# A change to a kernel

A Trainium2 kernel in Tile for eight cores. Each change is traced through the code before it is run; then its result is given, and at the end why.

## The inputs

From the reference program:

~~~python
D_MODEL = 1024
BATCH = 1
SEQ = 256
DEPTH = 1
HEAD_DIM = 64
H_SB = 6
H_MOBA = 5
H_DSA = 5
W_SB = H_SB * HEAD_DIM
W_MOBA = H_MOBA * HEAD_DIM
W_DSA = H_DSA * HEAD_DIM
MOBA_BLOCK = 256
MOBA_TOPK = 3
MOBA_Q_CHUNK = 64
DSA_TOPK_MAX = 256
IDX_HEADS = 8
IDX_DIM = 64
Q_BLOCK = 128
D_FF = -(-8 * D_MODEL // (3 * 256)) * 256
N_BRANCH = 3
D_IN = 3 * W_SB + 3 * W_MOBA + 3 * W_DSA + IDX_HEADS * IDX_DIM + IDX_DIM + IDX_HEADS + N_BRANCH * D_MODEL
RMS_EPS = 1e-6
NEG_BIG = -1e30
ALIBI_HEADS = H_MOBA + H_DSA
kernel_name = "hybrid_sb_moba_dsa_adaln_sandwich"
_drawn_inputs = setup_float32
def setup_float32(seed: int = 0) -> dict:
    key = jax.random.key(0)
    ks = jax.random.split(key, 16)
    nrm = lambda k, shape, s: jax.random.normal(k, shape, jnp.float32) * s
    L, D = DEPTH, D_MODEL
    return {
        "x": nrm(ks[0], (BATCH, SEQ, D), 1.0),
        "c": nrm(ks[1], (BATCH, D), 1.0),
        "w_ada": nrm(ks[2], (L, D, 6 * D), 0.5 * D ** -0.5),
        "b_ada": nrm(ks[3], (L, 6 * D), 0.01),
        "g_pre_mix": 1.0 + nrm(ks[4], (L, D), 0.02),
        "g_post_mix": 1.0 + nrm(ks[5], (L, D), 0.02),
        "w_in": nrm(ks[6], (L, D, D_IN), D ** -0.5),
        "b_gate": nrm(ks[7], (L, N_BRANCH * D), 0.01),
        "w_proj_sb": nrm(ks[8], (L, W_SB, D), W_SB ** -0.5),
        "w_proj_moba": nrm(ks[9], (L, W_MOBA, D), W_MOBA ** -0.5),
        "w_proj_dsa": nrm(ks[10], (L, W_DSA, D), W_DSA ** -0.5),
        "w_o": nrm(ks[11], (L, D, D), D ** -0.5),
        "g_pre_ffn": 1.0 + nrm(ks[12], (L, D), 0.02),
        "g_post_ffn": 1.0 + nrm(ks[13], (L, D), 0.02),
        "w_up": nrm(ks[14], (L, D, 2 * D_FF), D ** -0.5),
        "w_down": nrm(ks[15], (L, D_FF, D), D_FF ** -0.5),
    }
def setup_float32(seed=0):
    import zlib
    import numpy as np
    out = dict(_drawn_inputs(seed))
    spreads = {}
    factors = {'b_ada': 2.875,
     'g_pre_mix': 2.873,
     'g_post_mix': 8.0,
     'b_gate': 21.505,
     'g_pre_ffn': 22.579,
     'g_post_ffn': 33.176}
    for name, (base, spread) in spreads.items():
        noise = np.random.default_rng([zlib.crc32(name.encode()), seed]).standard_normal(out[name].shape)
        drawn = base * np.exp(spread * noise) if base else spread * noise
        out[name] = __import__('jax').numpy.asarray(drawn.astype(out[name].dtype))
    for name, factor in factors.items():
        out[name] = (out[name] * factor).astype(out[name].dtype)
    return out
def setup_inputs():
    return {k: jnp.asarray(v).astype(jnp.bfloat16) for k, v in setup_float32(0).items()}
~~~

## The kernel

This version passes the check below.

~~~python
import numpy as np
from concourse import mybir
import concourse.bass as bass
A = mybir.AluOpType
F = mybir.ActivationFunctionType
X = mybir.AxisListType.X
BF = mybir.dt.bfloat16
F32 = mybir.dt.float32
G8 = [list(range(8))]
ALL = ("core_a", "core_b", "hbm")
NEG = -1e30
def input_shard_spec():
    return {
        "c": (None, ALL),
        "w_ada": (None, ALL, None),
        "w_proj_sb": (None, None, ALL),
        "w_proj_moba": (None, None, ALL),
        "w_proj_dsa": (None, None, ALL),
        "w_o": (None, ALL, None),
        "w_down": (None, ALL, None),
    }
def _consts():
    import ml_dtypes
    bf = ml_dtypes.bfloat16
    q = np.arange(256)[:, None]
    k = np.arange(256)[None, :]
    strict = np.where(k < q, 0.0, 1.0)
    causal = np.where(k <= q, 0.0, 1.0)
    sl = (2.0 ** (-8.0 * np.arange(1, 11) / 10)).astype(np.float32)
    per = np.zeros(16, np.float32)
    per[6:11] = sl[0::2]
    per[11:16] = sl[1::2]
    al = np.zeros((32, 768), np.float32)
    r = per.copy()
    for i in range(3):
        p = r.astype(bf).astype(np.float32)
        al[i, 0:512] = np.repeat(p, 32)
        r = r - p
    al[0:3, 512:768] = np.arange(256, dtype=np.float32)[None]
    rep = NEG * np.tile(np.eye(32, dtype=np.float32), (1, 4))
    shared = np.concatenate([al, rep], 1)
    return np.concatenate([strict, causal, np.tile(shared, (8, 1))], 1).astype(np.float32).astype(bf)
def kernel(tc, ins, outs):
    with tc.manual_schedule():
        _body(tc, ins, outs)
def _body(tc, ins, outs):
    nc = tc.nc
    V, S, T, P = nc.vector, nc.scalar, nc.tensor, nc.gpsimd
    consts_d = nc.inline_tensor(_consts(), name="constsc")
    w_in = ins["w_in"][0]
    SYNC = mybir.DependencyInfo(mybir.DependencyClass.Sync, mybir.DependencyReason.DATA)
    def after(inst, on):
        tc.add_manual_dep(inst.ins, on.ins.name, SYNC, reason="pace")
    with tc.sbuf_pool(name="sb", bufs=1) as sb, tc.psum_pool(name="ps", bufs=1) as psp:
        n = [0]
        def t(shape, dt=F32, name=None):
            n[0] += 1
            return sb.tile(shape, dt, name=name or f"t{n[0]}")
        B = [psp.tile([128, 512], F32, name=f"bank{i}") for i in range(8)]
        x = t([128, 2, 1024], BF, "x")
        cc_ = t([128, 1], BF, "cc_")
        wa = t([128, 2048], BF, "wa")
        xo = t([128, 256], BF, "xo")
        wixk = t([128, 8, 72], BF, "wixk")
        wixq = t([128, 8, 512], BF, "wixq")
        prmA = t([56, 128], BF, "prmA")
        prmB = t([27, 128], BF, "prmB")
        cst = t([32, 1408], BF, "cst")
        mk = cst[:, 0:512].rearrange("p (a k) -> p a k", a=2)
        alib = cst[0:3, 512:1280]
        rep = cst[:, 1280:1408]
        msel = t([32, 256], BF, "msel")
        wqkv = t([128, 8, 384], BF, "wqkv")
        wg = t([128, 8, 3, 128], BF, "wg")
        wp = t([128, 8, 128], BF, "wp")
        wo = t([128, 1024], BF, "wo")
        wa2 = t([128, 4096], BF, "wa2")
        wup = t([128, 8, 2, 352], BF, "wup")
        wd = t([128, 3, 1024], BF, "wd")
        wz = t([128, 512], BF, "wz")
        idf = t([128, 128], F32, "idf")
        idb = t([128, 128], BF, "idb")
        onesf = t([128, 256], F32, "onesf")
        eps = t([128, 1], F32, "eps")
        G4 = t([128, 128], F32, "G4")
        repT = t([128, 32], F32, "repT")
        modp = t([128, 16], F32, "modp")
        modall = t([128, 8, 16], F32, "modall")
        modp2 = [t([128, 16], F32, f"modp2{i}") for i in range(2)]
        modall2 = [t([128, 8, 16], F32, f"modall2{i}") for i in range(2)]
        kixo = t([128, 32], F32, "kixo")
        kix = t([128, 8, 32], F32, "kix")
        ko = t([128, 256], BF, "ko")
        kall = t([128, 8, 256], BF, "kall")
        vo = t([128, 256], BF, "vo")
        vall = t([128, 8, 256], BF, "vall")
        qs = t([128, 8, 2, 32], BF, "qs")
        qall = t([128, 8, 64], BF, "qall")
        oT = [t([128, 4, 32], BF, f"oT{i}") for i in range(2)]
        oall = [t([128, 4, 8, 32], BF, f"oall{i}") for i in range(2)]
        yp = [t([128, 8, 32, 4], BF, f"yp{i}") for i in range(2)]
        yr = [t([128, 8, 128], BF, f"yr{i}") for i in range(2)]
        h2 = [t([128, 4, 32], BF, f"h2{i}") for i in range(2)]
        h2all = [t([128, 4, 8, 32], BF, f"h2all{i}") for i in range(2)]
        zp = [t([128, 8, 32, 4], BF, f"zp{i}") for i in range(2)]
        zr = [t([128, 8, 128], BF, f"zr{i}") for i in range(2)]
        fo = t([128, 256], BF, "fo")
        foall = t([128, 8, 256], BF, "foall")
        def load(out, in_, on=None):
            d = nc.sync.dma_start(out=out, in_=in_)
            if on is not None:
                after(d, on)
            return d
        xsrc = ins["x"][0].rearrange("(t p) d -> p t d", p=128)
        wqix = w_in[:, 3072:3584].rearrange("(k p) n -> p k n", p=128)
        load(x[:, 0, :], xsrc[:, 0, :])
        nc.scalar.dma_start(out=cc_[:], in_=ins["c"][0].rearrange("(p o) -> p o", o=1))
        load(x[:, 1, :], xsrc[:, 1, :])
        pid = nc.sync.partition_id()
        load(xo[:], ins["x"][0, bass.ds(pid * 32, 32), :].rearrange("r (a c) -> (r a) c", a=4))
        for i in range(2):
            nc.scalar.dma_start(out=wa[:, 1024 * i:1024 * i + 1024], in_=ins["w_ada"][0, :, 1024 * i:1024 * i + 1024])
        S.preload_act_table_set("natural_log_exp_and_others")
        load(prmA[0:48, :], ins["b_ada"][0].rearrange("(r p) -> r p", p=128))
        load(prmA[48:56, :], ins["g_pre_mix"][0].rearrange("(r p) -> r p", p=128))
        load(wixk[:], w_in[:, 3584:3656].rearrange("(k p) n -> p k n", p=128))
        load(wixq[:, 0:2, :], wqix[:, 0:2, :])
        V.memset(wz[:], 0.0)
        P.memset(eps[:], 1e-6)
        P.memset(idf[:], 1.0)
        P.affine_select(out=idf[:], in_=idf[:], pattern=[[1, 128]], compare_op=A.is_equal, fill=0.0, base=0, channel_multiplier=-1)
        P.tensor_copy(idb[:], idf[:])
        P.memset(G4[:], 1.0)
        g4 = G4[:].rearrange("p (g a) -> p g a", a=4)
        P.affine_select(out=g4, in_=g4, pattern=[[-4, 32], [0, 4]], compare_op=A.is_ge, fill=0.0, base=0, channel_multiplier=1)
        P.affine_select(out=g4, in_=g4, pattern=[[4, 32], [0, 4]], compare_op=A.is_ge, fill=0.0, base=3, channel_multiplier=-1)
        P.memset(onesf[:], 1.0)
        P.memset(qs[:], 0.0)
        def warm(k, b=7):
            for _ in range(k):
                T.matmul(B[b][:], wz[:, 0:128], wz[:], start=True, stop=True)
        with tc.collective(
            replica_groups=G8, sems=16,
            shared_outs=[modall[:], modall2[0][:], modall2[1][:], kix[:], kall[:], vall[:], qall[:], oall[0][:], oall[1][:], yr[0][:], yr[1][:], h2all[0][:], h2all[1][:], zr[0][:], zr[1][:], foall[:]],
        ) as cc:
            ns = [0]
            def send(*pairs, **kw):
                i = ns[0]
                ns[0] += 1
                inc = 0
                for dst, src, kw in pairs:
                    inc += cc.remote_dma_broadcast_einops(dst, src, remote_sem=cc.sems[i], **kw)
                cc.wait_inc(cc.sems[i], inc, acquire=[p[0] for p in pairs])
            AG2 = dict(repeat="R p f -> S p R f")
            AG3 = dict(repeat="R p c f -> S p c R f")
            A2A = dict(rearrange="R p S f -> S p R f")
            warm(9)
            e = t([128, 1])
            S.activation(e[:], cc_[:], F.Exp, scale=-1.0)
            ss = t([128, 2])
            ssb = t([128, 2])
            sq = t([128, 1024])
            sq2 = t([128, 1024])
            S.activation(sq[:], x[:, 0, :], F.Square, accum_out=ss[:, 0:1])
            S.activation(sq[:, 0:512], x[:, 1, 0:512], F.Square, accum_out=ssb[:, 0:1])
            V.tensor_scalar(out=e[:], in0=e[:], scalar1=1.0, scalar2=None, op0=A.add)
            V.reciprocal(e[:], e[:])
            ca = t([128, 1])
            V.tensor_tensor(out=ca[:], in0=e[:], in1=cc_[:], op=A.mult)
            chl = t([128, 2], BF)
            V.tensor_copy(chl[:, 0:1], ca[:])
            V.tensor_tensor(out=chl[:, 1:2], in0=ca[:], in1=chl[:, 0:1], op=A.subtract)
            V.scalar_tensor_tensor(out=sq2[:, 0:512], in0=x[:, 1, 512:1024], scalar=1.0, in1=x[:, 1, 512:1024], op0=A.mult, op1=A.mult, accum_out=ssb[:, 1:2])
            V.tensor_tensor(out=ss[:, 1:2], in0=ssb[:, 0:1], in1=ssb[:, 1:2], op=A.add)
            sso = t([128, 1])
            V.scalar_tensor_tensor(out=sq2[:, 512:768], in0=xo[:], scalar=1.0, in1=xo[:], op0=A.mult, op1=A.mult, accum_out=sso[:])
            rst = t([128, 2])
            S.activation(rst[:], ss[:], F.Ln, scale=1.0 / 1024, bias=eps[:])
            S.activation(rst[:], rst[:], F.Exp, scale=-0.5)
            D = t([128, 3, 2, 128], BF, "D")
            def diag_hi(i, r):
                S.activation(D[:, i, 0, :], idf[:], F.Copy, scale=r)
            def diag_lo(i, r):
                return V.scalar_tensor_tensor(out=D[:, i, 1, :], in0=idf[:], scalar=r, in1=D[:, i, 0, :], op0=A.mult, op1=A.subtract)
            diag_hi(1, rst[:, 1:2])
            pm = B[4]
            for j in range(16):
                T.matmul(pm[:, 2 * j:2 * j + 2], wa[:, 128 * j:128 * j + 128], chl[:], start=True, stop=True)
            T.matmul(B[5][:, 0:1], G4[:], sso[:], start=True, stop=True)
            warm(2)
            rso = t([128, 1])
            S.activation(rso[:], B[5][:, 0:1], F.Ln, scale=1.0 / 1024, bias=eps[:])
            S.activation(rso[:], rso[:], F.Exp, scale=-0.5)
            diag_hi(2, rso[:])
            modi = V.tensor_reduce(out=modp[:], in_=pm[:, 0:32].rearrange("p (j two) -> p j two", two=2), axis=X, op=A.add)
            V.tensor_scalar(out=D[:, 0, 0, :], in0=idb[:], scalar1=rst[:, 0:1], scalar2=None, op0=A.mult)
            send((modall[:], modp[:], AG2))
            lo0 = diag_lo(0, rst[:, 0:1])
            diag_lo(2, rso[:])
            diag_lo(1, rst[:, 1:2])
            V.tensor_reduce(out=repT[:], in_=idf[:].rearrange("p (m q) -> p q m", m=4), axis=X, op=A.add)
            load(wixq[:, 2:4, :], wqix[:, 2:4, :], lo0)
            load(wixq[:, 4:8, :], wqix[:, 4:8, :])
            load(prmB[24:27, :], ins["b_gate"][0].rearrange("(b r) -> b r", b=3)[:, bass.ds(pid * 128, 128)])
            for i, nm in enumerate(["g_post_mix", "g_pre_ffn", "g_post_ffn"]):
                load(prmB[8 * i:8 * i + 8, :], ins[nm][0].rearrange("(r p) -> r p", p=128))
            load(cst[:], consts_d[bass.ds(pid * 32, 32), :])
            def xt(tt, j0, j1):
                for j in range(j0, j1):
                    o = (j % 2) * 256 + tt * 128
                    for hl in range(2):
                        T.matmul(B[j // 2][:, o:o + 128], x[:, tt, 128 * j:128 * j + 128], D[:, tt, hl, :], start=(hl == 0), stop=(hl == 1))
            xt(0, 0, 8)
            prmT = t([128, 83], F32, "prmT")
            T.matmul(B[5][:, 128:184], prmA[:], idb[0:56, 0:56], start=True, stop=True)
            S.copy(prmT[:, 0:56], B[5][:, 128:184])
            for j in range(2):
                for hl in range(2):
                    T.matmul(B[6][:, 128 * j:128 * j + 128], xo[:, 128 * j:128 * j + 128], D[:, 2, hl, :], start=(hl == 0), stop=(hl == 1))
            xt(1, 0, 8)
            warm(3)
            m16 = t([128, 16], F32, "m16")
            V.tensor_reduce(out=m16[:], in_=modall[:].rearrange("p r f -> p f r"), axis=X, op=A.add)
            V.tensor_tensor(out=m16[:], in0=m16[:], in1=prmT[:, 0:16], op=A.add)
            a1 = t([128, 8], F32, "a1")
            V.scalar_tensor_tensor(out=a1[:], in0=m16[:, 8:16], scalar=1.0, in1=prmT[:, 48:56], op0=A.add, op1=A.mult)
            def ja(ap):
                return ap.rearrange("p (a j) -> p j a", j=2)
            ho = t([128, 8, 32], F32, "ho")
            V.tensor_tensor(out=ho[:].rearrange("p (j a) r -> p j r a", j=2), in0=B[6][:, 0:256].rearrange("p (j r a) -> p j r a", j=2, a=4), in1=ja(a1[:]).unsqueeze(2).broadcast_to([128, 2, 32, 4]), op=A.mult)
            V.tensor_tensor(out=ho[:].rearrange("p (j a) r -> p j a r", j=2), in0=ho[:].rearrange("p (j a) r -> p j a r", j=2), in1=ja(m16[:, 0:8]).unsqueeze(3).broadcast_to([128, 2, 4, 32]), op=A.add)
            hown = t([128, 8, 2, 32], BF, "hown")
            V.tensor_copy(hown[:, :, 0, :], ho[:])
            V.tensor_tensor(out=hown[:, :, 1, :], in0=ho[:], in1=hown[:, :, 0, :], op=A.subtract)
            hT = t([128, 8, 256], BF, "hT")
            def hchunk(j, eng):
                src = B[j // 2][:, (j % 2) * 256:(j % 2) * 256 + 256]
                if eng is S:
                    return S.activation(hT[:, j, :], src, F.Identity, scale=a1[:, j:j + 1], bias=m16[:, j:j + 1])
                return V.tensor_scalar(out=hT[:, j, :], in0=src, scalar1=a1[:, j:j + 1], scalar2=m16[:, j:j + 1], op0=A.mult, op1=A.add)
            for j in range(6):
                hch = hchunk(j, S)
            hchunk(6, V)
            korder = [2 * a + j for j in range(2) for a in range(4)]
            for i, k in enumerate(korder):
                for d in range(2):
                    T.matmul(B[4][64 * d:64 * d + 64, 0:64], wixk[:, k, 0:64], hown[:, i, :, :].rearrange("p a b -> p (a b)"), start=(i == 0), stop=(i == 7), tile_position=(0, 64 * d))
            kixi = V.tensor_reduce(out=kixo[:], in_=B[4][:, 0:64].rearrange("p (a b) -> p b a", a=2), axis=X, op=A.add)
            send((kix[:], kixo[:], AG2))
            hchunk(7, V)
            for i, k in enumerate(korder):
                for a in range(2):
                    T.matmul(B[5][0:32, 64:72], hown[:, i, a, :], wixk[:, k, 64:72], start=(i == 0 and a == 0), stop=(i == 7 and a == 1))
            w32 = t([32, 8], F32, "w32")
            S.copy(w32[:], B[5][0:32, 64:72])
            for m in range(4):
                for i, k in enumerate(korder):
                    T.matmul(B[6][:, 64 * m:64 + 64 * m], wixq[:, k, 128 * m:128 * m + 128], hown[:, i, :, :].rearrange("p a b -> p (a b)"), start=(i == 0), stop=(i == 7))
            qix = t([128, 4, 32], F32, "qix")
            V.tensor_reduce(out=qix[:], in_=B[6][:, 0:256].rearrange("p (m a b) -> p m b a", m=4, a=2), axis=X, op=A.add)
            for m in range(4):
                T.matmul(B[5][32 * m:32 * m + 32, 128:130], idf[0:32, 0:32], w32[:, 2 * m:2 * m + 2], start=True, stop=True, tile_position=(0, 32 * m))
            wv = t([128, 2], F32, "wv")
            S.copy(wv[:], B[5][:, 128:130])
            lw = t([128, 2, 32], F32, "lw")
            for par in range(2):
                V.tensor_scalar(out=lw[:, par, :], in0=repT[:], scalar1=wv[:, par:par + 1], scalar2=None, op0=A.mult)
            T.matmul(B[7][:, 0:27], prmB[:], idb[0:27, 0:27], start=True, stop=True)
            S.copy(prmT[:, 56:83], B[7][:, 0:27])
            for j in range(3):
                for i in range(2):
                    h = pid * 2 + i
                    ge6 = h >= 6
                    ge11 = h >= 11
                    base = h * 64 + ge6 * 768 + ge11 * 640
                    step = 384 - ge6 * 64
                    load(wqkv[:, :, j * 128 + i * 64: j * 128 + i * 64 + 64],
                         w_in[:, bass.ds(base + step * j, 64)].rearrange("(k p) n -> p k n", p=128), kixi if (i, j) == (0, 1) else None)
            wada2 = ins["w_ada"][0, :, 2048:6144]
            def load_wg(b, on=None):
                load(wg[:, :, b, :], w_in[:, bass.ds(pid * 128 + (3656 + 1024 * b), 128)].rearrange("(k p) n -> p k n", p=128), on)
            load_wg(0)
            load(wa2[:, 0:1024], wada2[:, 0:1024])
            kixf = kix[:].rearrange("p r f -> p (r f)")
            pl = [B[4][:, 0:256], B[5][:, 0:256]]
            for m in range(4):
                for par in range(2):
                    T.matmul(pl[par][32 * m:32 * m + 32, :], qix[64 * par:64 * par + 64, m, :], kixf[64 * par:64 * par + 64, :], start=True, stop=True, tile_position=(64 * par, 32 * m))
            warm(2)
            rl = t([128, 2, 256], F32, "rl")
            S.activation(rl[:, 0, :], pl[0], F.Relu)
            V.tensor_scalar(out=rl[:, 1, :], in0=pl[1], scalar1=0.0, scalar2=None, op0=A.max)
            for par in range(2):
                T.matmul(B[6][0:32, 0:256], lw[:, par, :], rl[:, par, :], start=(par == 0), stop=(par == 1))
            work = t([32, 256], F32, "work")
            V.scalar_tensor_tensor(out=work[:], in0=mk[:, 1, :], scalar=NEG, in1=B[6][0:32, 0:256], op0=A.mult, op1=A.add)
            m8 = t([32, 8], F32, "m8")
            def top_a():
                V.max(out=m8[:], in_=work[:])
            def top_b():
                return V.match_replace(out=work[:], in_to_replace=m8[:], in_values=work[:], imm_value=-3e38)
            for j in range(2):
                for k in range(8):
                    T.matmul(B[j][:, 0:256], wqkv[:, k, 128 * j:128 * j + 128], hT[:, k, :], start=(k == 0), stop=(k == 7))
            for tt in range(2):
                for k in range(8):
                    T.matmul(B[2][:, 128 * tt:128 * tt + 128], hT[:, k, 128 * tt:128 * tt + 128], wqkv[:, k, 256:384], start=(k == 0), stop=(k == 7))
            for i in range(2):
                S.activation(qs[64 * i:64 * i + 64, :, i, :], B[0][64 * i:64 * i + 64, 0:256].rearrange("p (s f) -> p s f", s=8), F.Copy, scale=0.125)
            S.copy(ko[:], B[1][:, 0:256])
            send((qall[:], qs[:].rearrange("p s i f -> p s (i f)"), A2A), (kall[:], ko[:], AG2))
            S.preload_act_table_set("softplus")
            vi = S.copy(vo[:], B[2][:, 0:256])
            send((vall[:], vo[:], AG2))
            for _ in range(6):
                top_a()
                top_b()
            kx = alib[:, 512:768]
            msk = [mk[:, 0, :], mk[:, 1, :], msel[:]]
            sc = [B[3][:, 0:256], B[4][:, 0:256], B[5][:, 0:256], B[6][:, 0:256]]
            def scores(t4):
                first = True
                if t4 > 0:
                    T.matmul(sc[t4], alib[:, 128 * t4:128 * t4 + 128], kx, start=True, stop=False)
                    first = False
                for j in range(4):
                    h = 4 * t4 + j
                    R, i = h // 2, h % 2
                    T.matmul(sc[t4][32 * j:32 * j + 32, :], qall[:, R, 32 * i:32 * i + 32], kall[:, R, :], start=first, stop=False, tile_position=(0, 32 * j))
            def masks(t4, parts):
                for j0, j1, m in parts:
                    T.matmul(sc[t4][32 * j0:32 * j1, :], rep[:, 32 * j0:32 * j1], msk[m], start=False, stop=True, tile_position=(0, 32 * j0))
            pt = [t([128, 256], BF, f"p{i}") for i in range(4)]
            PT = [t([128, 2, 128], BF, f"PT{i}") for i in range(4)]
            ptb = [B[0][:, 0:256], B[1][:, 0:256], B[0][:, 256:512], B[1][:, 256:512]]
            po = [B[2][:, 256:384], B[3][:, 256:384]]
            li = t([128, 4], F32, "li")
            nm = t([128, 4], F32, "nm")
            dg = t([128, 4, 128], BF, "dg")
            P.memset(li[0:64, 1:2], 1.0)
            def smax(t4, r0):
                V.tensor_reduce(out=nm[r0:128, t4:t4 + 1], in_=sc[t4][r0:128, :], axis=X, op=A.max, negate=True)
            def sexp(t4, r0):
                S.activation(pt[t4][r0:128, :], sc[t4][r0:128, :], F.Exp, bias=nm[r0:128, t4:t4 + 1], accum_out=li[r0:128, t4:t4 + 1])
            def sdiag(t4):
                V.reciprocal(li[:, t4:t4 + 1], li[:, t4:t4 + 1])
                V.tensor_scalar(out=dg[:, t4, :], in0=idb[:], scalar1=li[:, t4:t4 + 1], scalar2=None, op0=A.mult)
            def ptmm(t4):
                m = idb[:] if t4 == 0 else dg[:, t4, :]
                for kb in range(2):
                    T.matmul(ptb[t4][:, 128 * kb:128 * kb + 128], pt[t4][:, 128 * kb:128 * kb + 128], m, start=True, stop=True)
            def ptcopy(t4, eng):
                o = PT[t4][:].rearrange("p a b -> p (a b)")
                if eng is S:
                    S.copy(o, ptb[t4])
                else:
                    V.tensor_copy(o, ptb[t4])
            def pvmm(t4):
                for j in range(4):
                    h = 4 * t4 + j
                    R, i = h // 2, h % 2
                    for kb in range(2):
                        c0 = 128 * kb + 64 * i
                        T.matmul(po[t4 // 2][64 * i:64 * i + 64, 32 * (R % 4):32 * (R % 4) + 32], vall[:, R, c0:c0 + 64], PT[t4][:, kb, 32 * j:32 * j + 32], start=(kb == 0), stop=(kb == 1), tile_position=(0, 64 * i))
            hb = t([128, 3], F32, "hb")
            P.tensor_scalar(out=hb[:], in0=prmT[:, 80:83], scalar1=0.5, scalar2=None, op0=A.mult)
            gt = t([128, 3, 256], F32, "gt")
            pgs = [B[7][:, 0:256], B[1][:, 256:512], B[2][:, 0:256]]
            def gate(b):
                for k in range(8):
                    T.matmul(pgs[b], wg[:, k, b, :], hT[:, k, :], start=(k == 0), stop=(k == 7))
            def gtanh(b):
                S.activation(gt[:, b, :], pgs[b], F.Tanh, bias=hb[:, b:b + 1], scale=0.5)
            load_wg(1, vi)
            load_wg(2)
            load(wp[:, 0:3, :], ins["w_proj_sb"][0].rearrange("(k p) n -> p k n", p=128))
            load(wp[:, 3:5, :], ins["w_proj_moba"][0, 0:256].rearrange("(k p) n -> p k n", p=128))
            load(wp[0:64, 5, :], ins["w_proj_moba"][0, 256:320])
            load(wp[64:128, 5, :], ins["w_proj_dsa"][0, 0:64])
            load(wp[:, 6:8, :], ins["w_proj_dsa"][0, 64:320].rearrange("(k p) n -> p k n", p=128))
            load(wo[:], ins["w_o"][0])
            load(wa2[:, 1024:2048], wada2[:, 1024:2048])
            gate(0)
            scores(0)
            masks(0, [(0, 4, 0)])
            scores(1)
            masks(1, [(0, 2, 0), (2, 4, 1)])
            scores(2)
            scores(3)
            masks(2, [(0, 3, 1)])
            sp = [t([128, 256], F32, f"sp{i}") for i in range(2)]
            zc = [t([128, 256], F32, f"zc{i}") for i in range(2)]
            rc = [t([128, 256], F32, f"rc{i}") for i in range(2)]
            S.activation(sp[0][:], sc[0], F.Softplus)
            S.activation(sp[1][0:64, :], sc[1][0:64, :], F.Softplus)
            S.copy(zc[0][:], sc[0])
            S.copy(zc[1][0:64, :], sc[1][0:64, :])
            S.preload_act_table_set("exp_and_others")
            def scan(i, r1):
                V.tensor_tensor_scan(out=rc[i][0:r1, ::-1], data0=onesf[0:r1, :], data1=sp[i][0:r1, ::-1], initial=0.0, op0=A.mult, op1=A.add)
            def subz(i, r1):
                P.tensor_tensor(out=rc[i][0:r1, :], in0=zc[i][0:r1, :], in1=rc[i][0:r1, :], op=A.subtract)
            top_a()
            scan(0, 128)
            subz(0, 128)
            top_b()
            top_a()
            scan(1, 64)
            subz(1, 64)
            top_b()
            V.scalar_tensor_tensor(out=msel[:], in0=work[:], scalar=-2e38, in1=mk[:, 1, :], op0=A.is_gt, op1=A.max)
            smax(1, 64)
            gate(1)
            gtanh(0)
            S.activation(pt[0][:], rc[0][:], F.Exp)
            S.activation(pt[1][0:64, :], rc[1][0:64, :], F.Exp)
            ptmm(0)
            ptcopy(0, S)
            pvmm(0)
            gtanh(1)
            masks(2, [(3, 4, 2)])
            masks(3, [(0, 4, 2)])
            gate(2)
            sexp(1, 64)
            smax(2, 0)
            smax(3, 0)
            sexp(2, 0)
            sdiag(1)
            sexp(3, 0)
            sdiag(2)
            ptmm(1)
            ptcopy(1, S)
            ptmm(2)
            sdiag(3)
            ptcopy(2, S)
            pvmm(1)
            ptmm(3)
            pvmm(2)
            ptcopy(3, V)
            S.copy(oT[0][:].rearrange("p a b -> p (a b)"), po[0])
            send((oall[0][:], oT[0][:], AG3))
            pvmm(3)
            o2 = V.tensor_copy(oT[1][:].rearrange("p a b -> p (a b)"), po[1])
            send((oall[1][:], oT[1][:], AG3))
            gtanh(2)
            S.preload_act_table_set("natural_log_exp_and_others")
            def mod_part(bank, i):
                for j in range(16):
                    T.matmul(bank[:, 2 * j:2 * j + 2], wa2[:, 128 * (16 * i + j):128 * (16 * i + j) + 128], chl[:], start=True, stop=True)
                V.tensor_reduce(out=modp2[i][:], in_=bank[:, 0:32].rearrange("p (j two) -> p j two", two=2), axis=X, op=A.add)
                send((modall2[i][:], modp2[i][:], AG2))
            m32 = t([128, 32], F32, "m32")
            m32t = t([128, 4, 16], F32, "m32t")
            vec = t([128, 3, 8], F32, "vec")
            bc = t([128, 3, 2, 32, 4], F32, "bc")
            row = t([128, 3, 256], F32, "row")
            def mod_sum(i):
                a_ = modall2[i]
                m_ = m32[:, 16 * i:16 * i + 16]
                P.tensor_tensor(out=m32t[:], in0=a_[:, 0:4, :], in1=a_[:, 4:8, :], op=A.add)
                P.tensor_tensor(out=m32t[:, 0:2, :], in0=m32t[:, 0:2, :], in1=m32t[:, 2:4, :], op=A.add)
                P.tensor_tensor(out=m_, in0=m32t[:, 0, :], in1=m32t[:, 1, :], op=A.add)
                P.tensor_tensor(out=m_, in0=m_, in1=prmT[:, 16 + 16 * i:32 + 16 * i], op=A.add)
            def rowbc(v_):
                for j in range(2):
                    P.tensor_copy(bc[:, v_, j, :, :], ja(vec[:, v_, :])[:, j, :].unsqueeze(1).broadcast_to([128, 32, 4]))
            def rowvec(v_, bank, eng=S):
                for j in range(2):
                    T.matmul(bank[:, 128 * j:128 * j + 128], bc[:, v_, j, :, :].rearrange("p r a -> p (r a)"), idf[:], start=True, stop=True)
                if eng is S:
                    S.copy(row[:, v_, :], bank[:, 0:256])
                else:
                    V.tensor_copy(row[:, v_, :], bank[:, 0:256])
            mod_part(B[0], 0)
            mod_sum(0)
            P.tensor_tensor(out=vec[:, 0, :], in0=m32[:, 0:8], in1=prmT[:, 56:64], op=A.mult)
            rowbc(0)
            def load_up(g, kh, on=None):
                load(wup[:, 4 * kh:4 * kh + 4, g, :], ins["w_up"][0, 512 * kh:512 * kh + 512, bass.ds(pid * 352 + g * 2816, 352)].rearrange("(k p) n -> p k n", p=128), on)
            load(wa2[:, 2048:4096], wada2[:, 2048:4096], o2)
            load_up(0, 0)
            load_up(0, 1)
            groups = [
                [(0, 0, 128), (1, 0, 128), (2, 0, 128)],
                [(3, 0, 128), (4, 0, 128), (5, 0, 64)],
                [(5, 64, 128), (6, 0, 128), (7, 0, 128)],
            ]
            pb = [B[1][:, 0:256], B[5][:, 0:256], B[6][:, 0:256]]
            def proj(b, i):
                c, r0, r1 = groups[b][i]
                T.matmul(pb[b], wp[r0:r1, c, :], oall[c // 4][r0:r1, c % 4, :, :].rearrange("p r f -> p (r f)"), start=(i == 0), stop=(i == 2))
            mg = [t([128, 256], BF, f"mg{b}") for b in range(3)]
            mt = [t([128, 256], BF, f"mt{b}") for b in range(3)]
            for i in range(3):
                proj(0, i)
            V.scalar_tensor_tensor(out=mg[0][:], in0=gt[:, 0, :], scalar=1.0, in1=pb[0], op0=A.add, op1=A.mult)
            proj(1, 0)
            warm(1)
            proj(1, 1)
            proj(1, 2)
            for i in range(3):
                proj(2, i)
            V.scalar_tensor_tensor(out=mt[1][:], in0=gt[:, 1, :], scalar=1.0, in1=pb[1], op0=A.add, op1=A.mult)
            V.scalar_tensor_tensor(out=mt[2][:], in0=gt[:, 2, :], scalar=1.0, in1=pb[2], op0=A.add, op1=A.mult)
            V.tensor_tensor(out=mg[1][:], in0=mt[1][:], in1=mg[0][:], op=A.add)
            V.tensor_tensor(out=mg[2][:], in0=mt[2][:], in1=mg[1][:], op=A.add)
            def evac(src, dst, a, scale, eng):
                out = dst[:, :, :, a]
                in_ = src.rearrange("p (s r) -> p s r", s=8)
                if eng is S:
                    return S.activation(out, in_, F.Copy, scale=scale)
                return V.tensor_scalar(out=out, in0=in_, scalar1=scale, scalar2=None, op0=A.mult)
            warm(3)
            yb = [0, 2, 3, 4, 1, 5, 6, 7]
            for j in range(2):
                for a in range(4):
                    c = 2 * a + j
                    py = B[yb[4 * j + a]][:, 0:256]
                    T.matmul(py, wo[:, 128 * c:128 * c + 128], mg[2][:], start=True, stop=True)
                    ye = evac(py, yp[j], a, 0.5, S if a % 2 == 0 else V)
                send((yr[j][:], yp[j][:].rearrange("p s r a -> p s (r a)"), A2A))
            load_up(1, 0, ye)
            load_up(1, 1)
            rowvec(0, B[0])
            mod_part(B[2], 1)
            mod_sum(1)
            P.tensor_scalar(out=vec[:, 1, :], in0=m32[:, 16:24], scalar1=1.0, scalar2=None, op0=A.add)
            P.tensor_tensor(out=vec[:, 1, :], in0=vec[:, 1, :], in1=prmT[:, 64:72], op=A.mult)
            rowbc(1)
            P.tensor_tensor(out=vec[:, 2, :], in0=m32[:, 24:32], in1=prmT[:, 72:80], op=A.mult)
            rowbc(2)
            warm(3)
            scr = t([128, 256], F32, "scr")
            scr2 = t([128, 256], F32, "scr2")
            def rstd(cols, dst):
                for i, ap in enumerate(cols):
                    T.matmul(dst, G4[:], ap, start=(i == 0), stop=(i == len(cols) - 1))
                r = t([128, 1])
                S.activation(r[:], dst, F.Ln, scale=1.0 / 1024, bias=eps[:])
                S.activation(r[:], r[:], F.Exp, scale=-0.5)
                return r
            def normed_add(src, ys, gg, base, out, slot):
                q2 = t([128, 2])
                u = t([128, 256])
                for j in range(2):
                    y = ys[j][:, 0:128]
                    for R in range(8):
                        T.matmul(y, src[j][:, R, :], idb[:], start=(R == 0), stop=(R == 7))
                    S.activation(scr[:, 128 * j:128 * j + 128], y, F.Square, accum_out=q2[:, j:j + 1])
                    V.tensor_tensor(out=u[:, 128 * j:128 * j + 128], in0=y, in1=gg[:, 128 * j:128 * j + 128], op=A.mult)
                r = rstd([q2[:, 0:1], q2[:, 1:2]], slot)
                return V.scalar_tensor_tensor(out=out, in0=u[:], scalar=r[:], in1=base, op0=A.mult, op1=A.add)
            x1 = t([128, 256], F32, "x1")
            normed_add(yr, [B[3], B[4]], row[:, 0, :], xo[:], x1[:], B[1][:, 0:1])
            q2 = t([128, 2])
            S.activation(scr[:, 0:128], x1[:, 0:128], F.Square, accum_out=q2[:, 0:1])
            V.scalar_tensor_tensor(out=scr2[:, 0:128], in0=x1[:, 128:256], scalar=1.0, in1=x1[:, 128:256], op0=A.mult, op1=A.mult, accum_out=q2[:, 1:2])
            rowvec(1, B[0], V)
            r2 = rstd([q2[:, 0:1], q2[:, 1:2]], B[5][:, 4:5])
            warm(3)
            h2t = t([128, 256], BF, "h2t")
            for j in range(2):
                V.scalar_tensor_tensor(out=h2t[:, 128 * j:128 * j + 128], in0=x1[:, 128 * j:128 * j + 128], scalar=r2[:], in1=row[:, 1, 128 * j:128 * j + 128], op0=A.mult, op1=A.mult)
            S.preload_act_table_set("silu_and_others")
            for j in range(2):
                hp = B[5 + j][:, 256:384]
                T.matmul(hp, h2t[:, 128 * j:128 * j + 128], idb[:], start=True, stop=True)
                h2i = V.tensor_tensor(out=h2[j][:], in0=hp.rearrange("p (r a) -> p a r", a=4), in1=ja(m32[:, 8:16])[:, j, :].unsqueeze(2).broadcast_to([128, 4, 32]), op=A.add)
                send((h2all[j][:], h2[j][:], dict(repeat="R p a f -> S p a R f")))
            load(wd[:, 0:2, :], ins["w_down"][0, 0:256].rearrange("(k p) n -> p k n", p=128), h2i)
            load(wd[0:96, 2, :], ins["w_down"][0, 256:352])
            warm(4)
            at = t([128, 3, 256], BF, "at")
            th = t([128, 3, 256], F32, "th")
            ub = [[B[0][:, 0:256], B[1][:, 0:256]], [B[5][:, 0:256], B[6][:, 0:256]], [B[2][:, 0:256], B[3][:, 0:256]]]
            def up(j, m, g):
                M = 128 if m < 2 else 96
                for a in range(4):
                    T.matmul(ub[m][g][0:M, :], wup[:, 2 * a + j, g, 128 * m:128 * m + M], h2all[j][:, a, :, :].rearrange("p r f -> p (r f)"), start=(j == 0 and a == 0), stop=(j == 1 and a == 3))
            for m in range(3):
                for g in range(2):
                    up(0, m, g)
            for m in range(3):
                M = 128 if m < 2 else 96
                for g in range(2):
                    up(1, m, g)
                S.activation(th[0:M, m, :], ub[m][0][0:M, :], F.Silu)
                V.tensor_tensor(out=at[0:M, m, :], in0=ub[m][1][0:M, :], in1=th[0:M, m, :], op=A.mult)
            zs = [4, 7, 0, 1, 5, 6, 2, 3]
            def down(i, ms):
                c = 2 * (i % 4) + i // 4
                for m in ms:
                    M = 128 if m < 2 else 96
                    T.matmul(B[zs[i]][:, 0:256], wd[0:M, m, 128 * c:128 * c + 128], at[0:M, m, :], start=(m == 0), stop=(m == 2))
            for i in range(4):
                down(i, (0, 1))
            for i in range(8):
                down(i, (2,) if i < 4 else (0, 1, 2))
                evac(B[zs[i]][:, 0:256], zp[i // 4], i % 4, 1.0, S if i % 2 == 0 else V)
                if i % 4 == 3:
                    send((zr[i // 4][:], zp[i // 4][:].rearrange("p s r a -> p s (r a)"), A2A))
            S.preload_act_table_set("natural_log_exp_and_others")
            rowvec(2, B[4])
            warm(3, 7)
            normed_add(zr, [B[0], B[1]], row[:, 2, :], x1[:], fo[:], B[5][:, 8:9])
            for i in range(2):
                send((foall[64 * i:64 * i + 64], fo[64 * i:64 * i + 64, :], AG2))
        osrc = outs[0][0].rearrange("(R r) (a c) -> (r a) R c", r=32, a=4)
        nc.sync.dma_start(out=osrc[0:64], in_=foall[0:64])
        nc.scalar.dma_start(out=osrc[64:128], in_=foall[64:128])
~~~

## The check

Each version is built for the chip and then run in the instruction-level simulator with its race detector on. The run must end, and the outputs must be finite and agree with the reference within bounds. A version can fail by a data race, a semaphore race, a deadlock, NaN or inf, wrong values, a read of memory that it has not written, or a refusal by the build. The simulator fills memory that was never written with NaN and refuses most reads of bytes that still belong to an earlier tile. Tile gives a tile its slot at its first write; tiles of one tag take their slots in the order in which the code first writes them, while other ready work may be reordered; a deadlock over slots is found when the kernel is built.

## Change 1, to the kernel above

~~~diff
--- before.py
+++ after.py
@@ -114,13 +114,13 @@
         xsrc = ins["x"][0].rearrange("(t p) d -> p t d", p=128)
         wqix = w_in[:, 3072:3584].rearrange("(k p) n -> p k n", p=128)
         load(x[:, 0, :], xsrc[:, 0, :])
-        nc.scalar.dma_start(out=cc_[:], in_=ins["c"][0].rearrange("(p o) -> p o", o=1))
+        S.preload_act_table_set("natural_log_exp_and_others")
+        P.dma_start(out=cc_[:], in_=ins["c"][0].rearrange("(p o) -> p o", o=1))
         load(x[:, 1, :], xsrc[:, 1, :])
+        P.dma_start(out=wa[:, 0:1024], in_=ins["w_ada"][0, :, 0:1024])
         pid = nc.sync.partition_id()
         load(xo[:], ins["x"][0, bass.ds(pid * 32, 32), :].rearrange("r (a c) -> (r a) c", a=4))
-        for i in range(2):
-            nc.scalar.dma_start(out=wa[:, 1024 * i:1024 * i + 1024], in_=ins["w_ada"][0, :, 1024 * i:1024 * i + 1024])
-        S.preload_act_table_set("natural_log_exp_and_others")
+        load(wa[:, 1024:2048], ins["w_ada"][0, :, 1024:2048])
         load(prmA[0:48, :], ins["b_ada"][0].rearrange("(r p) -> r p", p=128))
         load(prmA[48:56, :], ins["g_pre_mix"][0].rearrange("(r p) -> r p", p=128))
         load(wixk[:], w_in[:, 3584:3656].rearrange("(k p) n -> p k n", p=128))
@@ -175,30 +175,30 @@
             sso = t([128, 1])
             V.scalar_tensor_tensor(out=sq2[:, 512:768], in0=xo[:], scalar=1.0, in1=xo[:], op0=A.mult, op1=A.mult, accum_out=sso[:])
             rst = t([128, 2])
+            rso = t([128, 1])
+            D = t([128, 3, 2, 128], BF, "D")
+            prmT = t([128, 83], F32, "prmT")
             S.activation(rst[:], ss[:], F.Ln, scale=1.0 / 1024, bias=eps[:])
             S.activation(rst[:], rst[:], F.Exp, scale=-0.5)
-            D = t([128, 3, 2, 128], BF, "D")
+            pm = B[4]
+            for j in range(8):
+                T.matmul(pm[:, 2 * j:2 * j + 2], wa[:, 128 * j:128 * j + 128], chl[:], start=True, stop=True)
+            T.matmul(B[5][:, 0:1], G4[:], sso[:], start=True, stop=True)
+            for j in range(8, 16):
+                T.matmul(pm[:, 2 * j:2 * j + 2], wa[:, 128 * j:128 * j + 128], chl[:], start=True, stop=True)
+            S.activation(rso[:], B[5][:, 0:1], F.Ln, scale=1.0 / 1024, bias=eps[:])
+            S.activation(D[:, 1, 0, :], idf[:], F.Copy, scale=rst[:, 1:2])
+            S.activation(rso[:], rso[:], F.Exp, scale=-0.5)
             def diag_hi(i, r):
-                S.activation(D[:, i, 0, :], idf[:], F.Copy, scale=r)
+                V.tensor_scalar(out=D[:, i, 0, :], in0=idb[:], scalar1=r, scalar2=None, op0=A.mult)
             def diag_lo(i, r):
                 return V.scalar_tensor_tensor(out=D[:, i, 1, :], in0=idf[:], scalar=r, in1=D[:, i, 0, :], op0=A.mult, op1=A.subtract)
-            diag_hi(1, rst[:, 1:2])
-            pm = B[4]
-            for j in range(16):
-                T.matmul(pm[:, 2 * j:2 * j + 2], wa[:, 128 * j:128 * j + 128], chl[:], start=True, stop=True)
-            T.matmul(B[5][:, 0:1], G4[:], sso[:], start=True, stop=True)
-            warm(2)
-            rso = t([128, 1])
-            S.activation(rso[:], B[5][:, 0:1], F.Ln, scale=1.0 / 1024, bias=eps[:])
-            S.activation(rso[:], rso[:], F.Exp, scale=-0.5)
-            diag_hi(2, rso[:])
+            diag_hi(0, rst[:, 0:1])
             modi = V.tensor_reduce(out=modp[:], in_=pm[:, 0:32].rearrange("p (j two) -> p j two", two=2), axis=X, op=A.add)
-            V.tensor_scalar(out=D[:, 0, 0, :], in0=idb[:], scalar1=rst[:, 0:1], scalar2=None, op0=A.mult)
             send((modall[:], modp[:], AG2))
             lo0 = diag_lo(0, rst[:, 0:1])
+            diag_hi(2, rso[:])
             diag_lo(2, rso[:])
-            diag_lo(1, rst[:, 1:2])
-            V.tensor_reduce(out=repT[:], in_=idf[:].rearrange("p (m q) -> p q m", m=4), axis=X, op=A.add)
             load(wixq[:, 2:4, :], wqix[:, 2:4, :], lo0)
             load(wixq[:, 4:8, :], wqix[:, 4:8, :])
             load(prmB[24:27, :], ins["b_gate"][0].rearrange("(b r) -> b r", b=3)[:, bass.ds(pid * 128, 128)])
@@ -210,19 +210,20 @@
                     o = (j % 2) * 256 + tt * 128
                     for hl in range(2):
                         T.matmul(B[j // 2][:, o:o + 128], x[:, tt, 128 * j:128 * j + 128], D[:, tt, hl, :], start=(hl == 0), stop=(hl == 1))
+            T.matmul(B[7][:, 0:56], prmA[:], idb[0:56, 0:56], start=True, stop=True)
+            S.copy(prmT[:, 0:56], B[7][:, 0:56])
+            warm(1, 6)
             xt(0, 0, 8)
-            prmT = t([128, 83], F32, "prmT")
-            T.matmul(B[5][:, 128:184], prmA[:], idb[0:56, 0:56], start=True, stop=True)
-            S.copy(prmT[:, 0:56], B[5][:, 128:184])
             for j in range(2):
                 for hl in range(2):
                     T.matmul(B[6][:, 128 * j:128 * j + 128], xo[:, 128 * j:128 * j + 128], D[:, 2, hl, :], start=(hl == 0), stop=(hl == 1))
+            m16 = t([128, 16], F32, "m16")
+            V.tensor_reduce(out=m16[:], in_=modall[:].rearrange("p r f -> p f r"), axis=X, op=A.add)
+            diag_lo(1, rst[:, 1:2])
+            V.tensor_tensor(out=m16[:], in0=m16[:], in1=prmT[:, 0:16], op=A.add)
+            a1 = t([128, 8], F32, "a1")
             xt(1, 0, 8)
             warm(3)
-            m16 = t([128, 16], F32, "m16")
-            V.tensor_reduce(out=m16[:], in_=modall[:].rearrange("p r f -> p f r"), axis=X, op=A.add)
-            V.tensor_tensor(out=m16[:], in0=m16[:], in1=prmT[:, 0:16], op=A.add)
-            a1 = t([128, 8], F32, "a1")
             V.scalar_tensor_tensor(out=a1[:], in0=m16[:, 8:16], scalar=1.0, in1=prmT[:, 48:56], op0=A.add, op1=A.mult)
             def ja(ap):
                 return ap.rearrange("p (a j) -> p j a", j=2)
@@ -248,6 +249,7 @@
             kixi = V.tensor_reduce(out=kixo[:], in_=B[4][:, 0:64].rearrange("p (a b) -> p b a", a=2), axis=X, op=A.add)
             send((kix[:], kixo[:], AG2))
             hchunk(7, V)
+            V.tensor_reduce(out=repT[:], in_=idf[:].rearrange("p (m q) -> p q m", m=4), axis=X, op=A.add)
             for i, k in enumerate(korder):
                 for a in range(2):
                     T.matmul(B[5][0:32, 64:72], hown[:, i, a, :], wixk[:, k, 64:72], start=(i == 0 and a == 0), stop=(i == 7 and a == 1))
@@ -333,28 +335,26 @@
             pt = [t([128, 256], BF, f"p{i}") for i in range(4)]
             PT = [t([128, 2, 128], BF, f"PT{i}") for i in range(4)]
             ptb = [B[0][:, 0:256], B[1][:, 0:256], B[0][:, 256:512], B[1][:, 256:512]]
-            po = [B[2][:, 256:384], B[3][:, 256:384]]
-            li = t([128, 4], F32, "li")
+            po = [B[2][:, 256:384], B[4][:, 256:384]]
+            lb = [B[2][:, 384:512], B[4][:, 384:512]]
+            onesb = t([128, 64], BF, "onesb")
+            P.memset(onesb[:], 1.0)
             nm = t([128, 4], F32, "nm")
-            dg = t([128, 4, 128], BF, "dg")
-            P.memset(li[0:64, 1:2], 1.0)
             def smax(t4, r0):
                 V.tensor_reduce(out=nm[r0:128, t4:t4 + 1], in_=sc[t4][r0:128, :], axis=X, op=A.max, negate=True)
             def sexp(t4, r0):
-                S.activation(pt[t4][r0:128, :], sc[t4][r0:128, :], F.Exp, bias=nm[r0:128, t4:t4 + 1], accum_out=li[r0:128, t4:t4 + 1])
-            def sdiag(t4):
-                V.reciprocal(li[:, t4:t4 + 1], li[:, t4:t4 + 1])
-                V.tensor_scalar(out=dg[:, t4, :], in0=idb[:], scalar1=li[:, t4:t4 + 1], scalar2=None, op0=A.mult)
+                S.activation(pt[t4][r0:128, :], sc[t4][r0:128, :], F.Exp, bias=nm[r0:128, t4:t4 + 1])
             def ptmm(t4):
-                m = idb[:] if t4 == 0 else dg[:, t4, :]
                 for kb in range(2):
-                    T.matmul(ptb[t4][:, 128 * kb:128 * kb + 128], pt[t4][:, 128 * kb:128 * kb + 128], m, start=True, stop=True)
-            def ptcopy(t4, eng):
-                o = PT[t4][:].rearrange("p a b -> p (a b)")
+                    T.matmul(ptb[t4][:, 128 * kb:128 * kb + 128], pt[t4][:, 128 * kb:128 * kb + 128], idb[:], start=True, stop=True)
+            def ptcopy(t4, eng, kb=None):
+                o, i_ = PT[t4][:].rearrange("p a b -> p (a b)"), ptb[t4]
+                if kb is not None:
+                    o, i_ = PT[t4][:, kb, :], i_[:, 128 * kb:128 * kb + 128]
                 if eng is S:
-                    S.copy(o, ptb[t4])
+                    S.copy(o, i_)
                 else:
-                    V.tensor_copy(o, ptb[t4])
+                    V.tensor_copy(o, i_)
             def pvmm(t4):
                 for j in range(4):
                     h = 4 * t4 + j
@@ -362,10 +362,18 @@
                     for kb in range(2):
                         c0 = 128 * kb + 64 * i
                         T.matmul(po[t4 // 2][64 * i:64 * i + 64, 32 * (R % 4):32 * (R % 4) + 32], vall[:, R, c0:c0 + 64], PT[t4][:, kb, 32 * j:32 * j + 32], start=(kb == 0), stop=(kb == 1), tile_position=(0, 64 * i))
+            rl_ = [t([128, 128], F32, f"rl{i}") for i in range(2)]
+            def lmm(t4):
+                for j in range(4):
+                    h = 4 * t4 + j
+                    R, i = h // 2, h % 2
+                    if h >= 6:
+                        for kb in range(2):
+                            T.matmul(lb[t4 // 2][64 * i:64 * i + 64, 32 * (R % 4):32 * (R % 4) + 32], onesb[:], PT[t4][:, kb, 32 * j:32 * j + 32], start=(kb == 0), stop=(kb == 1), tile_position=(0, 64 * i))
             hb = t([128, 3], F32, "hb")
             P.tensor_scalar(out=hb[:], in0=prmT[:, 80:83], scalar1=0.5, scalar2=None, op0=A.mult)
             gt = t([128, 3, 256], F32, "gt")
-            pgs = [B[7][:, 0:256], B[1][:, 256:512], B[2][:, 0:256]]
+            pgs = [B[7][:, 0:256], B[3][:, 256:512], B[3][:, 0:256]]
             def gate(b):
                 for k in range(8):
                     T.matmul(pgs[b], wg[:, k, b, :], hT[:, k, :], start=(k == 0), stop=(k == 7))
@@ -396,53 +404,53 @@
             S.copy(zc[0][:], sc[0])
             S.copy(zc[1][0:64, :], sc[1][0:64, :])
             S.preload_act_table_set("exp_and_others")
-            def scan(i, r1):
+            def sbsum(i, r1):
                 V.tensor_tensor_scan(out=rc[i][0:r1, ::-1], data0=onesf[0:r1, :], data1=sp[i][0:r1, ::-1], initial=0.0, op0=A.mult, op1=A.add)
-            def subz(i, r1):
                 P.tensor_tensor(out=rc[i][0:r1, :], in0=zc[i][0:r1, :], in1=rc[i][0:r1, :], op=A.subtract)
             top_a()
-            scan(0, 128)
-            subz(0, 128)
+            sbsum(0, 128)
             top_b()
             top_a()
-            scan(1, 64)
-            subz(1, 64)
+            sbsum(1, 64)
             top_b()
             V.scalar_tensor_tensor(out=msel[:], in0=work[:], scalar=-2e38, in1=mk[:, 1, :], op0=A.is_gt, op1=A.max)
             smax(1, 64)
             gate(1)
-            gtanh(0)
             S.activation(pt[0][:], rc[0][:], F.Exp)
-            S.activation(pt[1][0:64, :], rc[1][0:64, :], F.Exp)
             ptmm(0)
             ptcopy(0, S)
-            pvmm(0)
-            gtanh(1)
+            S.activation(pt[1][0:64, :], rc[1][0:64, :], F.Exp)
             masks(2, [(3, 4, 2)])
             masks(3, [(0, 4, 2)])
             gate(2)
-            sexp(1, 64)
             smax(2, 0)
             smax(3, 0)
+            sexp(1, 64)
+            ptmm(1)
             sexp(2, 0)
-            sdiag(1)
             sexp(3, 0)
-            sdiag(2)
-            ptmm(1)
-            ptcopy(1, S)
+            ptcopy(1, V)
             ptmm(2)
-            sdiag(3)
+            lmm(1)
+            pvmm(0)
+            pvmm(1)
             ptcopy(2, S)
-            pvmm(1)
             ptmm(3)
+            ptcopy(3, V, 0)
+            ptcopy(3, S, 1)
+            lmm(2)
             pvmm(2)
-            ptcopy(3, V)
-            S.copy(oT[0][:].rearrange("p a b -> p (a b)"), po[0])
+            lmm(3)
+            V.reciprocal(rl_[0][:, 96:128], lb[0][:, 96:128])
+            V.tensor_copy(oT[0][:, 0:3, :].rearrange("p a b -> p (a b)"), po[0][:, 0:96])
+            V.tensor_tensor(out=oT[0][:, 3, :], in0=po[0][:, 96:128], in1=rl_[0][:, 96:128], op=A.mult)
             send((oall[0][:], oT[0][:], AG3))
             pvmm(3)
-            o2 = V.tensor_copy(oT[1][:].rearrange("p a b -> p (a b)"), po[1])
+            V.reciprocal(rl_[1][:], lb[1])
+            o2 = V.tensor_tensor(out=oT[1][:].rearrange("p a b -> p (a b)"), in0=po[1], in1=rl_[1][:], op=A.mult)
             send((oall[1][:], oT[1][:], AG3))
-            gtanh(2)
+            for b in range(3):
+                gtanh(b)
             S.preload_act_table_set("natural_log_exp_and_others")
             def mod_part(bank, i):
                 for j in range(16):
~~~

### Trace

1. The diff, hunk by hunk.
 - Loads: `cc_` and `wa[:, 0:1024]` move to the Pool queue, `wa[:, 1024:2048]` to SP. The table preload moves ahead of them.
 - Stats: `rso`, `D` and `prmT` are declared earlier. The `pm` matmuls (B[4]) split 8/8 around the G4 matmul (B[5]). `D[:,1,0]` is made on ACT, `D[:,0,0]` and `D[:,2,0]` on Vector. `warm(2)` goes, and `repT` moves later.
 - Transposes: the prmA product moves from B[5][128:184] to B[7][0:56]. `warm(1, 6)` is added, and `diag_lo(1)` and the `m16` reduction move ahead of `xt(1)`.
 - Attention buffers: `po[1]` moves from B[3] to B[4]. New: `lb` in B[2]/B[4] columns 384:512, `onesb`, `rl_`. Gone: `li`, `dg`, `sdiag`. `pgs` becomes B[7], B[3][256:512], B[3][0:256].
 - Attention order: `sbsum` merges scan and subtract, `lmm` is added, the normalisation moves after PV, and the three `gtanh` move to the end.

2. Loads. `P.dma_start(out=cc_[:], ...)` is a plain bf16 to bf16 copy between DRAM and SBUF, with no transpose, which the Trainium skill's DMA page allows from GpSimd. The shapes are [128,1] and [128,1024], with c and w_ada sharded to 128 rows. The two `wa` halves 0:1024 and 1024:2048 together cover what the loop covered. Readers are `S.activation(e[:], cc_[:] ...)`, the Vector multiply of `e` by `cc_[:]` and the `pm` matmuls, all later in the program, so Tile sets the waits. Pool then goes on to `P.memset(eps[:])`; nothing it issues before that depends on a later instruction. Closed.

3. D. Are all six D blocks written before `xt` and the xo product? `D[:,1,0]`: ACT, after `rst`. `D[:,0,0]`: `diag_hi(0, ...)`. `D[:,2,0]`: `diag_hi(2, rso[:])`, with rso written by the ACT Ln and Exp. The low halves are `lo0`, `diag_lo(2)` and `diag_lo(1)`. The last stands before `xt(1, 0, 8)` in the text and after the ACT write of `D[:,1,0]`. `idb` times an fp32 scalar, rounded to bf16, equals the rounded scale of `idf`, and the low half subtracts that same stored value. Values unchanged.

4. Cycle check for `diag_lo(1)`. It now sits on the Vector queue behind the `m16` reduction, which needs `modall` from all cores. Each core's `modp` needs only `pm`, which needs wa and chl. TensorE reaches `pm` before `xt(1)`. No core needs `xt(1)` to send `modp`, so this is a delay and not a cycle. The `m16` add needs `prmT[:, 0:16]`: its matmul precedes `xt(0)`, and its ACT copy follows the rso Exp, which needs only the G4 matmul. Closed.

5. B[7] and B[6] early. `warm(9)` wrote B[7]; the prmA product then starts fresh with `start=True`, ACT copies columns 0:56, and `warm(3)` overwrites the bank later. Tile tracks that write-after-read on the B[7] tile. `warm(1, 6)` is complete before the xo groups start with their own `start=True`. Closed.

6. `repT` is now written after `hchunk(7, V)`; its first reader is the `lw` tensor_scalar, further down. Closed.

7. `lb` coverage, by hand. `lmm(1)`: h=4,5 are skipped; h=6,7 have R=3, i=0,1, writing partitions 0:64 and 64:128 of B[2] columns 480:512, which is `lb[0][:, 96:128]`. `lmm(2)`: h=8..11, R=4,5, columns 0:64 of `lb[1]`. `lmm(3)`: h=12..15, R=6,7, columns 64:128. The reciprocals read exactly `lb[0][:, 96:128]` and all of `lb[1]`. No unwritten read.

8. Is the sum the right one? `onesb` is [128 keys, 64], the moving operand `PT[t4][:, kb, 32*j:32*j+32]` is [128 keys, 32 queries], and kb=0,1 accumulates 256 keys. Each of 64 rows holds the row sum, aligned with `po` on the same partitions and columns. The weights are unnormalised exponentials with maximum 1, so the sum is at least 1 and the reciprocal is finite. Heads 0..5 (stick-breaking) take columns 0:96 (R=0,1,2) by plain copy, where before they had a factor of 1. `oT[0][:, 3, :]` is R=3, so all of oT[0] is filled.

9. `has_written`. Do the start flags in the shared B[2] and B[4] break an open group? The Trainium skill's PSUM page says a first matmul clears bits over the bank by quadrant, not data. In `lmm` and `pvmm` each group is two consecutive matmuls, kb=0 then kb=1, with nothing between. Earlier groups are finished and keep their data. sc[1] in B[4] has its last mask in `masks(1, ...)`, before. The open groups, sc[2] in B[5] and sc[3] in B[6], see no other start before `masks(2, [(3, 4, 2)])` and `masks(3, ...)`. Closed.

10. B[3]. `gate(1)` writes columns 256:512 and `gate(2)` 0:256, over sc[0]. The readers of sc[0] are the Softplus and `S.copy(zc[0][:], sc[0])`, both earlier in the program, so the writes wait for them. `gate(2)` clears bits of finished `gate(1)` only. `gtanh(1)` and `gtanh(2)` read both halves, and the next B[3] writer is the `py` matmul, after them. `gate(0)` stays in B[7] until the late `gtanh(0)`: between the two there is no `warm` call, whose default is bank 7. The next is `warm(1)` after `proj(1, 0)`. Closed.

11. `pt` and PT. `ptmm(1)` reads all of pt[1]: rows 0:64 from the Exp, rows 64:128 from `sexp(1, 64)`, both earlier. PT[3] is split: Vector kb=0, ACT kb=1, both reading B[1] columns 256:512. A simultaneous read of one bank would collide. Tile's bank tracker serialises any same-bank pair of two engines within a tensor, and B[1] is one tile. Closed by that ordering.

12. Queue order in attention. ACT: Exp pt0, copy PT0, Exp pt1, sexp 1..3, copy PT2, copy PT3 half, tanh. TensorE: gate1, ptmm0, masks, gate2, ptmm1, ptmm2, lmm1, pvmm0, pvmm1, ptmm3, lmm2, pvmm2, lmm3, pvmm3. Vector: smax2, smax3, PT1, PT3 half, reciprocals. PT1 waits for ptmm1; lmm1 waits for PT1; PT2 waits for ptmm2; lmm2 waits for PT2; PT3 waits for ptmm3. Every wait points to an earlier instruction, so there is no cycle.

13. Operands. `V.tensor_tensor(in0=po[1], in1=rl_[1][:])` has one PSUM input and one SBUF input, within the one-PSUM rule. `P.memset(onesb[:])` and `sbsum`'s Pool subtract touch SBUF only. Tanh runs before the switch to the natural-log set, under exp_and_others, which the Trainium skill lists with tanh. Names `rl0`, `rl1` and `onesb` are new. Space is nearly neutral: dg's 1024 bytes and li go, rl_'s 1024 bytes and onesb's 128 come.

14. Weighing. No fault was found. The riskiest new access is the late `gtanh` read of B[7] and B[3] after bank reuse, closed by the absence of any writer between `gate` and `gtanh`. Next is the shared-bank `lb`/`po`, closed by contiguous kb pairs. What is left is the Pool-queue loads beside the collective, whose internals are not printed. The forecast is a pass.

Verdict before the run: it passes the check (chance of passing: 88 in 100).

### Result

The version passed the check.

## Why change 1 passed

A near version read memory that it had not written, or went out of bounds:

~~~text
concourse.bass_interp.WorkerFailure: Worker process crashed during simulation: 1 (exit code 1), 2 (exit code 1), 3 (exit code 1), 4 (exit code 1), 5 (exit code 1), 6 (exit code 1), 7 (exit code 1), 8 (exit code 1)
Worker 1 raised RuntimeError: Attempt to read data for sbuf tensor repT_133 (id: 29) accessed memory that's uninitialized
(The other workers' errors are in this exception's `raised`, and on stderr.)
~~~

From that version to this one:

~~~diff
--- before.py
+++ after.py
@@ -250,4 +250,5 @@
             send((kix[:], kixo[:], AG2))
             hchunk(7, V)
+            V.tensor_reduce(out=repT[:], in_=idf[:].rearrange("p (m q) -> p q m", m=4), axis=X, op=A.add)
             for i, k in enumerate(korder):
                 for a in range(2):
@@ -269,5 +270,4 @@
             T.matmul(B[7][:, 0:27], prmB[:], idb[0:27, 0:27], start=True, stop=True)
             S.copy(prmT[:, 56:83], B[7][:, 0:27])
-            V.tensor_reduce(out=repT[:], in_=idf[:].rearrange("p (m q) -> p q m", m=4), axis=X, op=A.add)
             for j in range(3):
                 for i in range(2):
~~~

The change removes the `repT` reduction from its old place behind `diag_lo(1, rst[:, 1:2])` and writes it later. `repT` is read in one printed place: `V.tensor_scalar(out=lw[:, par, :], in0=repT[:], ...)`. In this version `V.tensor_reduce(out=repT[:], ...)` stands after `hchunk(7, V)` and before that loop, on the same engine, so Tile sees a write followed by a read.

The near version puts the identical reduction after `S.copy(prmT[:, 56:83], B[7][:, 0:27])`, which comes after the `lw` loop. The message, "Attempt to read data for sbuf tensor repT_133 ... uninitialized", names the tensor but not the reader; the `lw` line is the tensor's only reader in the printed code. The deciding rule comes from the message and the check: most reads, the `lw` read of `repT` among them, must find bytes already written. A dependency is drawn to an earlier write, and a write placed later cannot supply it.

The other risky move, `po` and `lb` in B[2] and B[4], holds because each kb=0, kb=1 pair is issued together, so a later `start` clears bits only of finished groups. By the Trainium skill's PSUM page it clears bits, not data.

The trace in hindsight. Step 6 decided the place that the near run shows to be fragile; steps 5, 9 and 10 closed the bank reuse, and steps 7 and 8 the coverage and the value of `lb`.

Step 14 is false in "the absence of any writer between `gate` and `gtanh`": `gate(2)` writes B[3] columns 0:256 between `gate(1)` and `gtanh(1)`. As step 10 says, `gate(1)`'s data in columns 256:512 stays.

Step 4's "needs only the G4 matmul" is too narrow: the rso `Exp` also stands on ACT's in-order queue behind `S.activation(D[:, 1, 0, :], ...)`, which needs `rst`, and its `Ln` reads `eps`. Its "needs only `pm`" is too narrow in the same way: the `modp` reduction stands on the Vector queue behind `diag_hi(0, rst[:, 0:1])`, which needs `rst`, and the second half of `pm` stands behind the G4 matmul. No cycle follows.

Step 1 is false in two places. `diag_lo(1)` already stood ahead of `xt(1)` and moves later, from before `xt(0)` to behind the `m16` reduction. Only `gtanh(0)` and `gtanh(1)` move to the end, since `gtanh(2)` already stood there.

The pass settles step 14's doubt about the Pool loads beside the unprinted collective, in the simulator alone. No run on a chip is shown.

To carry over. When a change moves the write of a constant tile later to shorten an engine's critical stretch, find the tile's first reader in program order and check that the write still stands before it.
